# A change to a kernel

A Trainium2 kernel in Tile. Each change is traced through the code before it is run; then its result is given, and at the end why.

## The inputs

From the reference program:

~~~python
D_MODEL = 1024
BATCH = 1
SEQ = 1024
DEPTH = 2
HEAD_DIM = 64
N_A_LAYERS = DEPTH // 2
N_B_LAYERS = DEPTH - N_A_LAYERS
MEM_LEN = 256
MEM_HEADS = 4
MEM_W = MEM_HEADS * HEAD_DIM
CONV_W = D_MODEL - MEM_W
CONV_K = 31
NSA_HEADS = (D_MODEL - MEM_W) // HEAD_DIM
NSA_W = NSA_HEADS * HEAD_DIM
NSA_KV_GROUPS = 2
HEADS_PER_GROUP = NSA_HEADS // NSA_KV_GROUPS
CMP_L = 32
CMP_STRIDE = 16
CMP_HID = 256
SEL_L = 64
N_SEL = 16
WIN = 512
Q_BLOCK = 128
D_FF = 4 * D_MODEL
KV_W = 6 * NSA_KV_GROUPS * HEAD_DIM
A_IN_W = 2 * CONV_W + MEM_W
B_IN_W = NSA_W + MEM_W + 3 * NSA_HEADS
kernel_name = 'yoco_conformer_nsa_hybrid'
_drawn_inputs = setup_inputs
def setup_inputs(seed: int = 0) -> dict:
    key = jax.random.key(seed)
    ks = iter(jax.random.split(key, 32))
    def w(shape, fan_in):
        return jax.random.normal(next(ks), shape, jnp.float32) * fan_in ** -0.5
    def gain(shape):
        return 1.0 + 0.1 * jax.random.normal(next(ks), shape, jnp.float32)
    def bias(shape):
        return 0.01 * jax.random.normal(next(ks), shape, jnp.float32)
    return {
        'x': jax.random.normal(next(ks), (BATCH, SEQ, D_MODEL), jnp.float32),
        'mem': jax.random.normal(next(ks), (BATCH, MEM_LEN, D_MODEL), jnp.float32),
        'norm_mix_g': gain((DEPTH, D_MODEL)),
        'norm_mlp_g': gain((DEPTH, D_MODEL)),
        'mem_norm_g': gain((D_MODEL,)),
        'w_mem_kv': w((DEPTH, D_MODEL, 2 * MEM_W), D_MODEL),
        'mem_q_norm_g': gain((DEPTH, HEAD_DIM)),
        'mem_k_norm_g': gain((DEPTH, HEAD_DIM)),
        'w_out': w((DEPTH, D_MODEL, D_MODEL), D_MODEL),
        'w_mlp_in': w((DEPTH, D_MODEL, D_FF), D_MODEL),
        'w_mlp_out': w((DEPTH, D_FF, D_MODEL), D_FF),
        'a_w_in': w((N_A_LAYERS, D_MODEL, A_IN_W), D_MODEL),
        'a_b_glu': bias((N_A_LAYERS, 2 * CONV_W)),
        'a_dw': w((N_A_LAYERS, CONV_K, CONV_W), CONV_K),
        'a_dw_b': bias((N_A_LAYERS, CONV_W)),
        'a_ln_g': gain((N_A_LAYERS, CONV_W)),
        'a_ln_b': bias((N_A_LAYERS, CONV_W)),
        'b_w_in': w((N_B_LAYERS, D_MODEL, B_IN_W), D_MODEL),
        'b_gate_b': bias((N_B_LAYERS, 3 * NSA_HEADS)),
        'b_q_norm_g': gain((N_B_LAYERS, HEAD_DIM)),
        'kv_norm_g': gain((D_MODEL,)),
        'w_kv': w((D_MODEL, KV_W), D_MODEL),
        'k_norm_g': gain((3, HEAD_DIM)),
        'cmp_pe_k': 0.1 * jax.random.normal(next(ks), (CMP_L, HEAD_DIM), jnp.float32),
        'cmp_pe_v': 0.1 * jax.random.normal(next(ks), (CMP_L, HEAD_DIM), jnp.float32),
        'cmp_w1_k': w((CMP_L * HEAD_DIM, CMP_HID), CMP_L * HEAD_DIM),
        'cmp_w2_k': w((CMP_HID, HEAD_DIM), CMP_HID),
        'cmp_w1_v': w((CMP_L * HEAD_DIM, CMP_HID), CMP_L * HEAD_DIM),
        'cmp_w2_v': w((CMP_HID, HEAD_DIM), CMP_HID),
    }
def setup_inputs(seed=0):
    import zlib
    import numpy as np
    out = dict(_drawn_inputs(seed))
    spreads = {}
    factors = {'mem_norm_g': 6.467,
     'mem_q_norm_g': 8.0,
     'mem_k_norm_g': 8.0,
     'a_b_glu': 8.0,
     'a_dw_b': 5.399,
     'a_ln_b': 8.0,
     'b_gate_b': 28.633,
     'b_q_norm_g': 8.0,
     'kv_norm_g': 3.464,
     'k_norm_g': 8.0,
     'cmp_pe_k': 8.0,
     'cmp_pe_v': 3.608}
    for name, (base, spread) in spreads.items():
        noise = np.random.default_rng([zlib.crc32(name.encode()), seed]).standard_normal(out[name].shape)
        drawn = base * np.exp(spread * noise) if base else spread * noise
        out[name] = __import__('jax').numpy.asarray(drawn.astype(out[name].dtype))
    for name, factor in factors.items():
        out[name] = (out[name] * factor).astype(out[name].dtype)
    return out
~~~

## The kernel

This version passes the check below. Parts that the changes do not touch are left out, as marked.

~~~python
import heapq
from contextlib import ExitStack
import concourse.bass as bass
import concourse.tile as tile
from concourse import mybir
from concourse.masks import make_identity
F32 = mybir.dt.float32
F32R = mybir.dt.float32r
I32 = mybir.dt.int32
AF = mybir.ActivationFunctionType
ALU = mybir.AluOpType
AX = mybir.AxisListType
MIXORD1 = (0, 1, 2, 3, 6, 7, 4, 5)
NHID = 6
# ... lines 15 to 26 stand in the diff
P = 128
KT = 8
HF = 512
NEG = -1e30
C_MIX0, C_MIX1, C_MLP0, C_MLP1, C_KV, C_MEM = 0, 8, 16, 24, 32, 40
C_BGLU, C_LNG, C_LNB, C_PEK, C_PEV, C_DWB = 48, 60, 66, 72, 88, 104
NCOLS = 110
R_MK, R_KN, R_GB = 0, 128, 320
NROWS, NQ = 356, 192
class K:
    def __init__(self):
        self.now = 0.0
        self.queue = []
        self.seq = 0
        self.running = False
    def pe(self, ns):
        self.now += ns
        if not self.running:
            self.run(self.now)
    def run(self, until):
        self.running = True
        while self.queue and self.queue[0][0] <= until:
            t, _, gen = heapq.heappop(self.queue)
            self.now = max(self.now, t)
            wait = next(gen, None)
            if wait is not None:
                self.start(gen, wait)
        self.running = False
    def start(self, gen, wait=0.0):
        self.seq += 1
        heapq.heappush(self.queue, (self.now + wait, self.seq, gen))
    def flush(self):
        self.run(float("inf"))
def mm3(k, ps, terms):
    nc = k.nc
    n = len(terms)
    for i, (lh, ll, rh, rl) in enumerate(terms):
        nc.tensor.matmul(ps, lhsT=lh, rhs=rh, start=(i == 0), stop=False)
        nc.tensor.matmul(ps, lhsT=lh, rhs=rl, start=False, stop=False)
        nc.tensor.matmul(ps, lhsT=ll, rhs=rh, start=False, stop=(i == n - 1))
    return 3 * n * ps.shape[-1] / 2.4
# ... lines 68 to 76 left out
def weight(k, src, scales=None, pool=None, raw=None):
    nc = k.nc
    n = src.shape[-1]
# ... lines 80 to 94 left out
def weights(k, src, n, pool=None):
    out = []
    for a in range(0, src.shape[-1], 512):
        hl = weight(k, src[:, a:min(a + 512, src.shape[-1])], pool=pool)
        out += [hl[:, :, j:j + n] for j in range(0, hl.shape[-1], n)]
    return out
def sq_add(k, acc, xk, first, eng=None):
# ... lines 102 to 104 left out
    else:
        sq = k.tmp.tile([P, HF], F32, tag="sq", name="sq", bufs=2)
        nc.scalar.activation(sq, xk, AF.Square)
        (eng or nc.gpsimd).tensor_tensor(acc, acc, sq, op=ALU.add)
def col_stats(k, parts, n, eps, ps=None):
# ... lines 110 to 112 left out
    for i, a in enumerate(parts):
        for j in range(4):
            nc.tensor.matmul(ps[:, j:j + 1], lhsT=a[:, j * P:(j + 1) * P], rhs=k.ones[:, 0:1],
                             start=(i == 0 and j == 0), stop=(i == len(parts) - 1 and j == 3))
    r = k.tmp.tile([P, 4], F32, tag="nr", name="nr", bufs=2)
# ... lines 118 to 127 left out
def norm_steps(k, act, x, parts, gcol, lo=None):
    nc = k.nc
    d = col_stats(k, parts, 1024, 1e-6)
    yield 5000
    r = col_bcast(k, d)
    for kt in range(KT):
        h = k.tmp.tile([P, HF], F32, tag="sq", name="h", bufs=2)
# ... lines 135 to 140 left out
def head_norm(k, pool, dst, src, nh, grow, eng=None):
    nc = k.nc
    n = src.shape[0]
# ... lines 144 to 146 left out
    nc.vector.tensor_reduce(m, sq.rearrange("p (h d) -> p h d", d=64), axis=AX.X, op=ALU.add)
# ... lines 148 to 150 left out
    d3 = dst.rearrange("p (h d) -> p h d", d=64)
    g3 = grow if len(grow.shape) == 3 else grow[:, None, :].to_broadcast([n, nh, 64])
    nc.vector.tensor_mul(d3, s3, r[:, :, None].to_broadcast([n, nh, 64]))
    (eng or nc.vector).tensor_tensor(d3, d3, g3, op=ALU.mult)
def key_stack(k, pool, kn, nh):
    n = kn.shape[0]
# ... lines 157 to 159 left out
def put_keys(k, khl, dst):
    nc = k.nc
    n, nh = khl.shape[0], khl.shape[1]
# ... lines 163 to 165 left out
    nc.scalar.activation(dst, ps, AF.Copy)
# ... lines 167 to 178 left out
def mem_kv(k, mp, zp, kv0, kv1, kvd, room):
    nc = k.nc
    mh = []
    for i in range(2):
        raw = mp.tile([P, 1024], F32, tag="mraw", name="mraw", bufs=2)
        nc.sync.dma_start(raw, k.i["memT"][i])
        for j in range(2):
            t = k.hid.tile([P, 2, 2, 256], F32R, tag="hid", name="mh", bufs=4)
            for kk in range(2):
# ... lines 188 to 193 left out
                mh.append(t[:, :, kk])
    raws = []
    for i in range(4):
        raws.append(room(i))
        nc.sync.dma_start(raws[i], k.i["w_mem_kv"][0, i])
    yield
    ms, rm, t2 = (zp.tile([P, 2], F32, name=n) for n in ("ms", "rm", "t2"))
# ... lines 201 to 213 left out
    def put(l, tt, ps, KS, V):
        kv = zp.tile([P, HF], F32, tag="kv", name="kv", bufs=2)
        nc.scalar.activation(kv, ps, AF.Copy, scale=rm[:, tt:tt + 1])
        split(nc, V[:, tt, :, 0:64], V[:, tt, :, 64:128], kv[:, 256:].rearrange("p (h d) -> p h d", d=64))
        kn = zp.tile([P, 256], F32, tag="kn", name="kn", bufs=1)
        head_norm(k, zp, kn, kv[:, :256], 4, k.rows[:, R_MK + 64 * l:R_MK + 64 * l + 64])
        khl = key_stack(k, zp, kn, 4)
# ... lines 221 to 236 left out
    nc.sync.dma_start(kvd[:, 0:1024], KS.rearrange("p h t -> p (h t)").bitcast(F32))
    nc.sync.dma_start(kvd[:, 1024:2048], V.rearrange("p t h d -> p (t h d)").bitcast(F32))
    yield
def mem_queries(k, pool, h, mq):
# ... lines 241 to 248 left out
    queries(k, pool, [(slice(2 * b, 2 * b + 2), pss[b]) for b in range(2)], by_pair(mq), k.mqg[:, 0])
def mem_attention(k, mp, q, kv, bufs, dst, tag):
    nc = k.nc
    KS, V = kv
# ... lines 253 to 255 left out
    def values(h, cp, pt):
# ... lines 257 to 259 left out
                nc.tensor.transpose(T[:, kt, c], pt[:, c, kt * P:(kt + 1) * P], k.ident)
        PT = []
        for kt in range(2):
            PT.append(mp.tile([P, 2, 256], F32R, tag="acc", name="PT", bufs=b3))
            split(nc, PT[kt][:, 0], PT[kt][:, 1], T[:, kt].rearrange("p c t -> p (c t)"))
        k.pe(430)
        yield 1300
        O = bank("ps_o")[:, :256]
        for kt in range(2):
            nc.tensor.matmul(O, lhsT=V[:, kt, h], rhs=PT[kt][:, 0], start=(kt == 0), stop=False)
            nc.tensor.matmul(O, lhsT=V[:, kt, h], rhs=PT[kt][:, 1], start=False, stop=(kt == 1))
        ev = mp.tile([64, 2, 256], F32, tag="sq", name="ev", bufs=2)
        nc.scalar.activation(ev[:, 0], O[64:128], AF.Copy)
        nc.vector.tensor_add(ev[:, 1], O[0:64], ev[:, 0])
        nc.sync.dma_start(dst(h, cp), ev[:, 1])
        k.pe(430)
    for cp in range(2):
        for h in range(4):
            Q = query_stack(k, mp, bank("ps_q"), q[:, cp, h], "sq", b1)
            k.pe(214)
            yield 1200
            S = bank("ps_s").rearrange("p (c m) -> p c m", c=2)
            for c in range(2):
                for x in range(2):
                    nc.tensor.matmul(S[:, c], lhsT=Q[:, x, c * P:(c + 1) * P], rhs=KS[:, h], start=(x == 0), stop=(x == 1))
            nm = mp.tile([P, 2], F32, tag="nm2", name="nm", bufs=2)
            ls = mp.tile([P, 2], F32, tag="ls2", name="ls", bufs=2)
            nc.vector.tensor_reduce(nm, S, axis=AX.X, op=ALU.max, negate=True)
            pt = mp.tile([P, 2, 256], F32, tag="a", name="pt", bufs=b2)
            for c in range(2):
                nc.scalar.activation(pt[:, c], S[:, c], AF.Exp, bias=nm[:, c:c + 1], accum_out=ls[:, c:c + 1])
            nc.vector.reciprocal(ls, ls)
            if NRM == 0:
                nc.gpsimd.tensor_tensor(pt, pt, ls[:, :, None].to_broadcast([P, 2, 256]), op=ALU.mult)
            for c in range(2):
                if NRM == 1:
                    nc.scalar.activation(pt[:, c], pt[:, c], AF.Copy, scale=ls[:, c:c + 1])
                if NRM == 2:
                    nc.vector.tensor_scalar(pt[:, c], pt[:, c], ls[:, c:c + 1], None, op0=ALU.mult)
            k.pe(430)
# ... lines 300 to 305 stand in the diff
            raw = act[kt][:, 1].bitcast(F32)
        else:
            raw = pool.tile([P, HF], F32, tag=tag, name="mix", bufs=bufs)
        k.nc.sync.dma_start(raw, src[:, kt])
        split(k.nc, act[kt][:, 0], act[kt][:, 1], raw)
def w_out(k, l, mix, x, resid, order, between=None):
    nc = k.nc
    acc = []
    parts = ((order[:6],), (order[6:],)) if between else ((order[:4], order[4:]),)
    for part in parts:
        if between and part == parts[1]:
            between()
# ... lines 318 to 324 stand in the diff
                    rs.append(x[o + i])
                ps.append(k.psum.tile([P, HF], F32, tag=k.tag, name="ps_wo", bufs=k.nps))
            for kts in part:
                lo = min(kts)
                w = [weights(k, k.i["w_out"][l, o + i][:, P * lo:P * (lo + len(kts))], P) for i in range(WG)]
                for kt in kts:
                    for i in range(WG):
                        wh, wl = (w[i][kt - lo][:, x] for x in range(2))
                        nc.tensor.matmul(ps[i], lhsT=wh, rhs=mix[kt][:, 0], start=kt == part[0][0], stop=False)
                        nc.tensor.matmul(ps[i], lhsT=wh, rhs=mix[kt][:, 1], start=False, stop=False)
                        nc.tensor.matmul(ps[i], lhsT=wl, rhs=mix[kt][:, 0], start=False, stop=kt == part[-1][-1])
            for i in range(WG):
                nc.vector.tensor_add(x[o + i], ps[i], rs[i])
                if part == parts[-1]:
                    if not acc:
                        acc.append(k.tmp.tile([P, HF], F32, tag="acc", name="acc", bufs=2))
                    sq_add(k, acc[0], x[o + i], o + i == 0, nc.vector if o + i > 5 else None)
                    if between:
                        w_scale(k, l, mix[order[o + i]], x[o + i], o + i)
            k.pe(3 * sum(map(len, part)) * WG * HF / 2.4)
    if not between:
        for o in range(KT):
            w_scale(k, l, mix[order[o]], x[o], o)
    return inv_rms(k, acc[0])
def w_scale(k, l, a, x, o):
    nc = k.nc
    g = k.cols[:, (C_MLP0, C_MLP1)[l] + o:][:, 0:1]
    nc.scalar.activation(a[:, 0], x, AF.Copy, scale=g)
    nc.vector.scalar_tensor_tensor(a[:, 1], x, g, a[:, 0].bitcast(F32), op0=ALU.mult, op1=ALU.subtract)
def inv_rms(k, acc):
    ps = k.psum.tile([P, HF], F32, tag=k.tag, name="ps_n", bufs=k.nps)
    d = col_stats(k, [acc], 1024, 1e-6, ps)
    yield None
    r = k.rpool.tile([P, HF], F32, tag="diag", name="r", bufs=1)
    k.nc.scalar.activation(r, col_bcast(k, d, ps), AF.Copy)
    yield r
def mlp(k, l, x, act, rms, after, order, held=0):
    nc = k.nc
    h = [act[kt] for kt in order]
    NC = 16
    marks, r = [], []
    def proj_in(c):
        hs = []
        both = c == 0 and k.nps == 4
        for js in ((0, 1),) if both else ((0,), (1,)):
# ... lines 370 to 383 left out
            for p_ in ps:
                hs.append(k.hid.tile([P, 2, HF], F32R, tag="hid", name="hid", bufs=4))
                a = k.tmp.tile([P, HF], F32, tag="a", name="a", bufs=2)
# ... lines 387 to 390 left out
        marks.append((m, k.last_lo))
# ... lines 392 to 410 left out
class Feed:
    def __init__(self, k, steps, total, weight):
        self.tc, self.steps, self.total, self.weight, self.done, self.at = k.tc, steps, total, weight, 0, 0
    def __call__(self, mark, w):
        self.at += w
        with self.tc.issue_after(mark.ins):
# ... lines 417 to 420 left out
def hidden(k, l, c, j, act, order, r, rms, dst, done):
# ... lines 422 to 437 left out
    a = dst()
# ... lines 439 to 443 left out
class Seven:
    G = 2
    def __init__(self, k, l, x, act, orders, p1, more, slot, hd, cut):
        self.k, self.l, self.x, self.act, self.orders = k, l, x, act, orders
        self.p1, self.more, self.slot, self.hd, self.cut = p1, more, slot, hd, cut
        self.count, self.r, self.marks, self.ring, self.first = 0, ([], []), [], {"b": 0, "w": 0}, True
    def wout(self, c, j, oh):
        return self.k.i["w_mlp_out"][self.l, 2 * c + j][:, oh * 512:oh * 512 + 512]
    def leaf(self):
        self.count += 1
        n = self.count % NHID
        p, b = (self.k.hid, 4) if n < 4 else (self.more, NHID - 4)
        return p.tile([P, 2, HF], F32R, tag="hid", name="leaf", bufs=b)
    def tile(self, c, j, hf, rms, hs):
        k, nc = self.k, self.k.nc
        def done(a):
            if c in self.cut:
                nc.sync.dma_start(self.hd[c, j], a)
            hs.append(self.leaf())
            _, m = split(nc, hs[-1][:, 0], hs[-1][:, 1], a)
            self.marks.append((m, k.last_lo))
        return hidden(k, self.l, c, j, self.act[hf], self.orders[hf], self.r[hf], rms,
                      lambda: k.tmp.tile([P, HF], F32, tag="a", name="a", bufs=2), done)
# ... lines 467 to 475 left out
    def outs(self, cs, hf, hs, after=None):
# ... lines 477 to 496 left out
    def plain(self, groups, hf, rms, after=None):
# ... lines 498 to 508 left out
    def pairs(self, cs, rms):
        k = self.k
        out = []
        for c in cs:
# ... lines 513 to 516 left out
            out.append(t)
        return out
    def late(self, pool, psum, cs, b2, chains, after, sizes, kept=None):
        k, nc, x, slot = self.k, self.k.nc, self.x, self.slot
        add, sub = ALU.add, ALU.subtract
        def tile(tag):
            return pool.tile([P, HF], F32, tag=tag, name=tag, bufs=sizes[tag])
        ops = []
        for c, t in zip(cs, b2):
# ... lines 526 to 545 left out
            ops.append({6: (a11, t2), 7: (a21, b12), 4: (a22, b21), 5: (s1, b11), 3: (a12, b22)})
        for chain in chains:
            ps = [psum.tile([P, HF], F32, tag="mm", name="ps_mo", bufs=6) for _ in range(4)]
            for z, (p, hf, o) in enumerate(chain):
                ws, bs = [], []
                for op in ops:
                    ws.append(slot(self.ring["w"] % 4, [P, 2, HF], F32R, "wl"))
                    self.ring["w"] += 1
                    split(nc, ws[-1][:, 0], ws[-1][:, 1], op[p][0], nc.gpsimd)
                    bs.append(self.leaf())
# ... lines 556 to 559 left out
                        for q, (u, v) in enumerate(((0, 0), (0, 1), (1, 0))):
                            nc.tensor.matmul(ps[i], lhsT=ws[y][:, u, m], rhs=bs[y][:, v], start=z + y + q == 0,
                                             stop=y == self.G - 1 and q == 2, skip_group_check=z > 0)
                    nc.vector.tensor_add(x[hf][o + i], x[hf][o + i], ps[i])
                    if after:
                        after(p, i)
                k.pe(12 * self.G * HF / 2.4)
    def add_p1(self, i):
        for hf, o in ((0, i), (0, i + 4), (1, i), (1, i + 4)):
            self.k.nc.gpsimd.tensor_tensor(self.x[hf][o], self.x[hf][o], self.p1[i], op=ALU.add)
    def lates(self, pool, psum, groups, rms, chains, after, sizes, kept=None):
        cur = self.pairs(groups[0], rms)
        for g, cs in enumerate(groups):
            last = g + 1 == len(groups)
            nxt = None if last else self.pairs(groups[g + 1], rms)
            self.late(pool, psum, cs, cur, chains, after if last else None, sizes, kept)
            if 0 < g < 5:
                self.add_p1(g - 1)
            cur = nxt
CHAINS = (((6, 1, 0), (7, 1, 4), (4, 0, 4)), ((5, 1, 4), (3, 1, 0)))
def conv(k, i, v, taps, out, csum, pool, nd):
    nc = k.nc
    more = None
    acc = k.psum.tile([P, HF], F32, tag="ca", name="ca", bufs=1)
    for lag in range(31):
        src, w = v[:, 32 - lag:32 - lag + HF], taps[:, i, lag:lag + 1]
        if lag == 0:
            nc.vector.tensor_scalar(acc, src, w, k.cols[:, C_DWB + i:C_DWB + i + 1], op0=ALU.mult, op1=ALU.add)
        elif lag < nd:
            nc.vector.scalar_tensor_tensor(out if lag == 30 else acc, src, w, acc, op0=ALU.mult, op1=ALU.add)
        elif lag == nd:
            more = pool.tile([P, HF], F32, tag="cmore", name="cmore", bufs=1)
            nc.scalar.activation(more, src, AF.Copy, scale=w)
        else:
            pr = pool.tile([P, HF], F32, tag="cprod", name="cprod", bufs=2)
            nc.scalar.activation(pr, src, AF.Copy, scale=w)
            nc.gpsimd.tensor_tensor(more, more, pr, op=ALU.add)
    if more is not None:
        nc.vector.tensor_add(out, acc, more)
    if i == 0:
# ... lines 600 to 613 stand in the diff
            for part in range(2):
                ps = k.psum.tile([P, HF], F32, tag="s", name="ps_a", bufs=3)
                k.pe(mm3(k, ps, [(w[part][kt][:, 0], w[part][kt][:, 1], h[hf][kt][:, 0], h[hf][kt][:, 1]) for kt in range(KT)]))
                nc.scalar.activation((a, ps)[part], ps, (AF.Identity, AF.Tanh)[part],
                                     bias=k.bgh[:, 6 * part + i:6 * part + i + 1], scale=0.5)
            nc.vector.scalar_tensor_tensor(v, ps, 1.0, a, op0=ALU.add, op1=ALU.mult)
        def first(i, pr):
            ws[i] = [weights(k, k.i["a_w"][part * 6 + i], P, pr if part and i else None) for part in range(2)]
            vA = ep.tile([P, 32 + HF], F32, tag="vA", name="vA", bufs=3)
            nc.gpsimd.memset(vA[:, 0:32], 0.0)
            half(i, 0, ws[i], vA[:, 32:])
            return vA
        ws = {}
        with tc.tile_pool(name="xfront", bufs=1, side="right") as xp:
            def load(hf):
                x, acc = [], [xp.tile([P, HF], F32, tag="facc", name="facc", bufs=4) for _ in range(2)]
                for kt in range(KT):
                    x.append(xp.tile([P, HF], F32, tag="x", name="x", bufs=15))
                    nc.sync.dma_start(x[kt], k.i["x"][hf, :, kt])
                    if kt < 2:
                        nc.scalar.activation(acc[kt], x[kt], AF.Square)
                        continue
                    sq = xp.tile([P, HF], F32, tag="fsq", name="fsq", bufs=2)
                    nc.scalar.activation(sq, x[kt], AF.Square)
                    j = 1 if kt in (3, 6) else 0
                    (nc.gpsimd if j else nc.vector).tensor_tensor(acc[j], acc[j], sq, op=ALU.add)
                return norm_steps(k, h[hf], x, acc, C_MIX0, lo=nc.gpsimd)
            na = load(0)
            mkv = mem_kv(k, xp, zp, kv, lambda: (mqp.tile([P, 4, 256], F32R, tag="mq0", name="KS1", bufs=2),
                                                 mqp.tile([P, 2, 4, P], F32R, tag="mq0", name="V1", bufs=2)), kvd, room)
            next(mkv)
            next(na)
            nc.sync.dma_start(k.rows, k.i["rows"][:, NQ:].to_broadcast([P, NROWS]))
            qg = k.mqg.rearrange("p l d -> p (l d)")
            nc.sync.dma_start(qg, k.i["rows"][:, :NQ].to_broadcast([P, NQ]))
            nc.vector.tensor_scalar(qg, qg, 0.125, None, op0=ALU.mult)
            next(na, None)
            next(mkv)
            h[1].extend(act_b())
            vA0 = first(0, None)
            nb = load(1)
            next(nb)
            next(nb, None)
            next(mkv)
            k.flush()
        vB, cvs, csum, taps = later()
        pr = left.enter_context(tc.tile_pool(name="pair", bufs=1, side="right"))
        nc.sync.dma_start(taps, k.i["taps"].rearrange("p (i l) -> p i l", i=6))
        def taps_of(i, vA):
            nc.gpsimd.tensor_copy(vB[i][:, 0:32], vA[:, HF:])
            conv(k, i, vA, taps, cvs[i], csum, ep, NDVE)
        k.lo_eng = nc.gpsimd
        taps_of(0, vA0)
        for what, i in zip(ORDER[::2], map(int, ORDER[1::2])):
            if what == "F":
                last = finish(cvs, csum)
                with tc.high_priority():
                    next(last)
            elif what == "G":
                with tc.high_priority():
                    marks = next(last)
            elif what == "N":
                with ExitStack() as after:
                    for m in marks:
                        after.enter_context(tc.issue_after(m.ins))
                    next(mqs, None)
                nc.sync.dma_start(m0d[:, 0:1024], mq.rearrange("p a h f -> p (a h f)"))
            elif what == "M":
                mq = mqp.tile([P, 2, 4, P], F32, tag="mq", name="mq0", bufs=1 + (MQB == 2))
                mqs = mem_queries(k, pr, h[i], mq)
                next(mqs)
# ... lines 685 to 695 stand in the diff
                half(i, 1, ws[i], vB[i][:, 32:])
        k.flush()
def mem_dst(mixd, hf):
    return lambda h, cp: mixd[hf, (h % 2) * 64:(h % 2) * 64 + 64, 6 + h // 2, cp * 256:cp * 256 + 256]
def conv_norm(k, mix, cvs, csum, early, order):
    nc = k.nc
    ps = k.psum.tile([P, HF], F32, tag=k.tag, name="ps_mu", bufs=k.nps)
    for n, t in enumerate((csum, cvs[5])):
        nc.tensor.matmul(ps, lhsT=k.ones, rhs=t, start=n == 0, stop=n == 1)
    acc = k.psum.tile([P, HF], F32, tag="ca", name="csq", bufs=1)
    for n, i in enumerate(order):
        c = cvs[i]
        nc.vector.scalar_tensor_tensor(c, ps, -1.0 / 768, c, op0=ALU.mult, op1=ALU.add)
        if n == 0:
            mark = nc.scalar.activation(acc, c, AF.Square)
            continue
        t = k.tmp.tile([P, HF], F32, tag="a", name="csq", bufs=2)
        mark = nc.scalar.activation(t, c, AF.Square)
        nc.vector.tensor_add(csum if n == 5 else acc, acc, t)
    d = col_stats(k, [csum], 768, 1e-5)
    r = col_bcast(k, d)
    k.marks = [mark] if early else []
    yield
    for n, i in enumerate(order):
        c, g, b = cvs[i], k.lngh[:, i:i + 1], k.lnbh[:, i:i + 1]
        nc.vector.scalar_tensor_tensor(c, r, g, c, op0=ALU.mult, op1=ALU.mult)
        z = k.tmp.tile([P, HF], F32, tag="sq", name="z", bufs=2)
        if ZP:
            nc.gpsimd.tensor_scalar(z, c, b, None, op0=ALU.add)
        else:
            nc.scalar.activation(z, c, AF.Identity, bias=b)
        t = k.tmp.tile([P, HF], F32, tag="a", name="t", bufs=2)
        nc.scalar.activation(t, c, AF.Tanh, bias=b)
        nc.vector.scalar_tensor_tensor(t, t, 1.0, z, op0=ALU.add, op1=ALU.mult)
        a, b = split(nc, mix[i][:, 0], mix[i][:, 1], t, nc.gpsimd if n in LOP else None)
        k.marks += [a, b] if n > 3 else []
def proj(k, h, srcs, scol, n=256):
    nc = k.nc
    per = 512 // n
    pss = [k.psum.tile([P, HF], F32, tag="a", name="ps_tok", bufs=4) for _ in range(4 // per)]
    kt = 0
    for src in srcs:
        parts = src.shape[-1] // n
        hl = weight(k, src, [k.cols[:, scol + kt + j:scol + kt + j + 1] for j in range(parts)])
        for c in range(4):
# ... lines 741 to 743 left out
            for j in range(parts):
# ... lines 745 to 749 left out
        kt += parts
# ... lines 751 to 757 left out
def queries(k, pool, pss, dst, g):
    nc = k.nc
    m = pool.tile([P, 16], F32, tag="hm", name="hm", bufs=2)
    for cs, ps in pss:
        n, c = cs.stop - cs.start, cs.start % 2
        nc.scalar.activation(dst[cs.start // 2][:, c:c + n], ps.rearrange("p (c h d) -> p c h d", c=n, d=64), AF.Copy)
        nc.scalar.activation(ps, ps, AF.Square)
        nc.vector.tensor_reduce(m[:, 4 * cs.start:4 * cs.stop], ps.rearrange("p (h d) -> p h d", d=64), axis=AX.X,
                                op=ALU.add)
    r = head_scale(k, pool, m, 16, pss[0][1])
    for b, d4 in enumerate(dst):
# ... lines 769 to 771 left out
def by_pair(mq):
    return [mq[:, a].rearrange("p h (c d) -> p c h d", c=2) for a in range(2)]
# ... lines 774 to 886 left out
def kv_tok(k, h, hf, cp, b, Kd, Vd):
# ... lines 888 to 892 left out
    for i in range(2):
# ... lines 894 to 897 left out
        nc.vector.tensor_reduce(m[:, 4 * i:4 * i + 4].rearrange("p (c g) -> p c g", c=2), p5[:, :, 1], axis=AX.X, op=ALU.add)
# ... lines 899 to 933 left out
def nsa(k, pool, psum, hf, q, mq, gate, KcS, Vc, masks, Kd, Vd, kvd, pslot, mem_dst, out, feed):
# ... lines 935 to 947 left out
    def mem_query(cp, h, *_):
        return query_stack(k, pool, bank(), mq[:, cp, h], "Q", 2)
# ... lines 950 to 952 left out
    def mem_scores(Q, cp, h, KS, V):
# ... lines 954 to 959 left out
        nc.vector.tensor_reduce(nm, S, axis=AX.X, op=ALU.max, negate=True)
# ... lines 961 to 965 left out
        return [(pt[:, :, kt * P:(kt + 1) * P], V[:, kt, h]) for kt in range(2)], False, mem_dst(h, cp)
    def scores(Q, c, g, j, KS, V):
# ... lines 968 to 978 left out
        if hf == 0:
# ... lines 980 to 982 left out
            parts = [(Sp[:, :, :Ws], r[:, 1]), (Wp[:, :, :Ww], r[:, 2])]
# ... lines 984 to 989 left out
        else:
# ... lines 991 to 997 left out
            parts = [(Sa, f[:, 0]), (Sb[:, :, :Ws - HF], r[:, 1]), (Wp, f[:, 1]), (sm[:, :, 0:P], r[:, 2])]
# ... lines 999 to 1004 left out
        for i in range(2):
            for chunk in chunks:
                ps = bank()
                at, mms, where = 0, [], []
                for keys, pieces in chunk:
                    b = at
                    for piece in pieces:
                        where.append((b, piece))
                        b += piece[0]
                    out_ = ps[:, at:b]
                    if len(keys.shape) == 3:
# ... lines 1016 to 1020 left out
                for a, (w, dst, mask, ix) in where:
                    if dst is None:
                        continue
                    m, s = nm[:, ix, i:i + 1], ps[:, a:a + w]
                    if mask is None:
                        nc.vector.tensor_reduce(m, s, axis=AX.X, op=ALU.max, negate=True)
# ... lines 1027 to 1030 left out
                    nc.scalar.activation(dst[:, i, 0:w], s, AF.Exp, bias=m, scale=1.0 if mask is None else -1.0, accum_out=l)
# ... lines 1032 to 1037 left out
        elif c == 0:
# ... lines 1039 to 1046 left out
        for t, sc in parts:
            nc.gpsimd.tensor_tensor(t, t, sc[:, :, None].to_broadcast([P, 2, t.shape[-1]]), op=ALU.mult)
# ... lines 1049 to 1052 left out
    def values(blocks, twice, dst):
        O = psum.tile([P, HF], F32, tag="o", name="ps_o", bufs=1)[:, :256]
        first = True
        for x in range(0, len(blocks), 2):
# ... lines 1057 to 1065 left out
            PT = pool.tile([P, 2, 512], F32R, tag="PT", name="PT", bufs=NPT)
# ... lines 1067 to 1084 left out
        nc.sync.dma_start(dst, ev.rearrange("p (i t) -> p i t", i=2) if twice else ev)
    def units():
        KS = pool.tile([P, 4, 256], F32R, tag="KS", name="KSm", bufs=1)
        V = pool.tile([P, 2, 4, P], F32R, tag="V", name="Vm", bufs=1)
        nc.sync.dma_start(KS.bitcast(F32), kvd[:, 0:1024].rearrange("p (h t) -> p h t", h=4))
        nc.sync.dma_start(V.bitcast(F32), kvd[:, 1024:2048].rearrange("p (t h d) -> p t h d", t=2, h=4))
# ... lines 1091 to 1115 left out
def attention(k, hf, x, acc, act, slot, pslot, gate, KcS, Vc, hTA, tail, masks, mixd, kvd, Kd, Vd, between):
    nc, tc, ins = k.nc, k.tc, k.i
    h = act
    with tc.tile_pool(name=f"psa{hf}", bufs=1, space=bass.MemoryType.PSUM) as k.psum, \
            tc.tile_pool(name=f"lay2{hf}", bufs=1, side="right") as lay, \
            tc.tile_pool(name=f"wa{hf}", bufs=1, side="right") as k.wpool:
        lay.tile([P, 40], F32, name="lay2")
        with tc.tile_pool(name=f"na{hf}", bufs=1, side="right") as k.tmp:
            k.start(norm_steps(k, h, x, [acc], None))
            k.flush()
        with tc.tile_pool(name=f"pa{hf}", bufs=1, side="right") as cp:
            steps = cmp_kv(k, cp, h, hf, slot, KcS, Vc, hTA, tail)
            next(steps)
            mq = slot(3, [P, 2, 4, P], F32, "mq")
            pss = proj(k, h, [ins["b_wm"][:, kt * 292:kt * 292 + 292] for kt in range(KT)], C_MIX1, 292)
# ... lines 1131 to 1135 left out
            queries(k, cp, [(cs, ps[:, :256]) for cs, ps in pss], by_pair(mq), k.mqg[:, 1])
# ... lines 1137 to 1143 left out
            for j in range(3):
                queries(k, cp, proj(k, h, [ins["b_wq"][j, i] for i in range(4)], C_MIX1),
                        [q[j][:, 2 * a:2 * a + 2].rearrange("p c (h d) -> p c h d", d=64) for a in range(2)], k.mqg[:, 2])
    feed = between()
    with tc.tile_pool(name=f"lay4{hf}", bufs=1, side="right") as lay, \
            tc.tile_pool(name=f"nsa{hf}", bufs=1, side="right") as pool, \
            tc.tile_pool(name=f"psn{hf}", bufs=1, space=bass.MemoryType.PSUM) as psum:
        lay.tile([P, 40], F32, name="lay4")
        nsa(k, pool, psum, hf, q, mq, gate, KcS[hf], Vc[hf], masks, Kd, Vd, kvd, pslot, mem_dst(mixd, hf), mixd[hf], feed)
def build(tc, ins, out):
    nc = tc.nc
    k = K()
    k.nc, k.tc, k.i = nc, tc, ins
    k.nraw, k.nhl, k.tag, k.lo_eng = NRAW, NHL, "mm", nc.gpsimd
    def pool(es, name, side="left"):
        return es.enter_context(tc.tile_pool(name=name, bufs=1, side=side))
    def lay(es, size, name, side="left"):
        if size:
            pool(es, name, side).tile([P, size // 4], F32, name=name)
    def psum_pool(name):
        return tc.tile_pool(name=name, bufs=1, space=bass.MemoryType.PSUM)
    with ExitStack() as es:
        cp = pool(es, "const")
        dram = es.enter_context(tc.tile_pool(name="scr", bufs=1, space=bass.MemoryType.DRAM))
        k.cols = cp.tile([P, NCOLS], F32, name="cols")
        k.rows = cp.tile([P, NROWS], F32, name="rows")
        nc.sync.dma_start(k.cols, ins["cols"])
# ... lines 1171 to 1179 left out
        xs = dram.tile([2, P, KT, HF], F32, name="xs")
        mixd = dram.tile([2, P, KT, HF], F32, name="mixd")
        kvd = dram.tile([P, 2048], F32, name="kvd")
        Kd = dram.tile([P, 2, 2, 1024], F32, name="Kd")
        Vd = dram.tile([P, 2, 2, 8, P], F32, name="Vd")
        k.wpool = pool(es, "w")
        k.hid = pool(es, "hid")
        k.tmp = pool(es, "tmp")
        k.rpool = k.tmp
        lay(es, 832, "lay0")
        ap = pool(es, "act")
        def act_tiles(hf):
            return [ap.tile([P, 2, HF], F32R, tag=f"act{hf}{kt}", name=f"act{hf}{kt}", bufs=1) for kt in range(KT)]
        def slots(p, name):
            return lambda j, shape, dtype, nm: p.tile(shape, dtype, tag=f"{name}{j}", name=nm, bufs=1)
        pslot = [slots(ap, f"act{hf}") for hf in range(2)]
        act = [act_tiles(0), []]
        rest, cv = ExitStack(), ExitStack()
        def conv_out(hf):
            cp = pool(cv, f"cv{hf}", "right")
            return [cp.tile([P, HF], F32, name=f"conv{hf}{i}") for i in range(6)], cp.tile([P, HF], F32, name=f"csum{hf}")
        def later():
            rp = pool(rest, "vB", "right")
            kept.append([rp.tile([P, 32 + HF], F32, name=f"vB{i}") for i in range(6)])
            kept.extend(conv_out(0))
            kept.append(rp.tile([P, 6, 31], F32, name="taps"))
            return kept
        kept = []
        k.nps = 4
        psA = ExitStack()
        k.psum = psA.enter_context(psum_pool("ps0"))
        kl = K()
        kl.__dict__.update({n: v for n, v in k.__dict__.items() if n not in ("now", "queue", "seq", "running")})
        kl.tag, kl.nps = "s", 3
        def finish_conv(hf, cvs, csum):
            steps = conv_norm(kl, act[hf], cvs, csum, hf == 0, [i for i in (MIXORD0, MIXORD)[hf] if i < 6])
            next(steps)
            yield
            if hf == 1:
# ... lines 1219 to 1226 stand in the diff
        gate = late.tile([P, 8, 36], F32, name="gate")
        KcS = [late.tile([P, 2, 64], F32R, name=f"KcS{v}") for v in range(2)]
        Vc = [late.tile([P, 2, P], F32R, name=f"Vc{v}") for v in range(2)]
        hTA = late.tile([P, 2, 64], F32, name="hTA")
        tail = late.tile([P, 4, 8], F32, name="tail")
        masks = (late.tile([P, 5 * P], F32, name="edge"), late.tile([P, 8, 64], F32, name="cm"))
        lay(es, 768, "lay1")
        xp = pool(es, "x")
        xslot = [slots(xp, f"x{hf}") for hf in range(2)]
        def x_tiles(hf):
            ts = [xslot[hf](j, [P, 2, HF], F32, f"x{hf}{j}") for j in range(4)]
            return [ts[kt // 2][:, kt % 2] for kt in range(KT)]
        x = [x_tiles(0)]
        def acc_tile(kk):
            return kk.tmp.tile([P, HF], F32, tag="acc", name="acc", bufs=2)
        k.lo_eng = nc.gpsimd
        def after0(hf, acc):
            def after(o):
                if o == 0:
                    acc.append(acc_tile(k))
                nc.sync.dma_start(xs[hf, :, o], x[hf][o])
                sq_add(k, acc[0], x[hf][o], o == 0)
            return after
        ka = K()
        ka.nc, ka.tc, ka.i = nc, tc, ins
        ka.cols, ka.rows, ka.ident, ka.ones = k.cols, k.rows, k.ident, k.ones
        ka.mqg, ka.kng = k.mqg, k.kng
# ... lines 1254 to 1272 stand in the diff
        marks = next(rest0)
        k.flush()
        x.append(x_tiles(1))
        nsa_masks(k, *masks)
        nc.gpsimd.tensor_scalar(KcS[0][:, :, 32:64], k.ident[:, 0:64].rearrange("p (a b) -> p a b", a=2), 0.0, None,
                                op0=ALU.mult)
        for i in range(6):
            with tc.issue_after(marks[MB[i]][0].ins), tc.issue_after(marks[MB[i]][1].ins):
                conv(k, i, vB[i], taps, cvs[i], csum, None, NDVEB)
        with tc.high_priority():
            with tc.tile_pool(name="ln1", bufs=1, side="right") as kl.tmp:
                list(finish_conv(1, cvs, csum))
            cv.close()
            rest.close()
            with tc.tile_pool(name="wo", bufs=1, side="right") as kl.wpool:
                kl.tmp, kl.rpool, kl.lo_eng, kl.nraw, kl.nhl = k.tmp, k.tmp, k.lo_eng, NRAW, NHL
                r = iter(list(w_out(kl, 0, act[1], x[1], ins["x"][1], MIXORD)))
        list(rest0)
        psA.close()
        k.psum = es.enter_context(psum_pool("ps2"))
        k.nps = 2
        def attend(hf, acc, between):
            attention(ka, hf, x[hf], acc, act[hf], xslot[hf], pslot[hf], gate, KcS, Vc, hTA, tail, masks, mixd, kvd, Kd,
                      Vd, between)
        attend(0, acc[0], lambda: None)
        acc = []
        list(mlp(k, 0, x[1], act[1], r, after0(1, acc), MIXORD))
        k.flush()
        hd = dram.tile([16, 2, P, HF], F32, name="hd")
        groups = [(c, c + 1) for c in range(0, 16, 2)]
        m1 = Seven(k, 1, x, act, (MIXORD, MIXORD1), None, pool(es, "hid2"), pslot[0], hd, range(16))
        feed = []
        def between():
            act[0], x[0] = act_tiles(0), x_tiles(0)
            load_mix(k, act[0], mixd[0], MIXORD, k.wpool, "raw", k.nraw)
            rms0 = w_out(k, 1, act[0], x[0], xs[0], MIXORD)
            m1.p1 = [k.tmp.tile([P, HF], F32, tag="acc" if i < 2 else "sq", name="p1", bufs=2) for i in range(4)]
            todo = m1.plain(groups, 0, rms0)
            feed.append(Feed(k, todo, 16 * 72 - 48, 8 * MEMHOP + 156 * HOP))
# ... lines 1312 to 1314 left out
        attend(1, acc[0], between)
# ... lines 1316 to 1318 left out
        ps3 = es.enter_context(psum_pool("ps3"))
        with tc.tile_pool(name="wb", bufs=1, side="right") as wb:
            ka.psum, ka.wpool, ka.tmp, ka.tag, ka.nps = ps3, k.wpool, wb, "mm", 6
            ka.nraw, ka.nhl = NRAW, NHL
            load_mix(ka, act[1], mixd[1], MIXORD1)
            rms1 = iter(list(w_out(ka, 1, act[1], x[1], xs[1], MIXORD1)))
# ... lines 1325 to 1329 left out
        k.flush()
def pack(inputs):
# ... lines 1332 to 1334 left out
    def kin(w):
        n = w.shape[1] // 128
        return c(w.reshape(8, 128, n, 128).transpose(2, 1, 0, 3).reshape(n, 128, 1024))
    def ktok(w, per):
        n = w.shape[1]
# ... lines 1340 to 1355 left out
    return {
# ... lines 1357 to 1361 left out
        "w_out": np.stack([kin(g["w_out"][l]) for l in range(L)]),
# ... lines 1363 to 1371 left out
def kernel(**inputs):
# ... lines 1373 to 1376 left out
    arrays, ins = {}, {}
    for name, a in pack(inputs).items():
        arrays[f"in_{name}_dram"] = a
        ins[name] = nc.dram_tensor(f"in_{name}_dram", a.shape, mybir.dt.from_np(a.dtype), kind="ExternalInput").ap()
    out = nc.dram_tensor("out_0_dram", (2, P, KT, HF), F32, kind="ExternalOutput").ap()
    with tile.TileContext(nc, schedule_with_timeline_sim=True) as tc:
        build(tc, ins, out)
# ... lines 1384 to 1386 left out
~~~

## The check

Each version is built for the chip and then run in the instruction-level simulator with its race detector on. The run must end, and the outputs must be finite and agree with the reference within bounds. A version can fail by a data race, a semaphore race, a deadlock, NaN or inf, wrong values, a read of memory that it has not written, or a refusal by the build. The simulator fills memory that was never written with NaN and refuses most reads of bytes that still belong to an earlier tile. Tile gives a tile its slot at its first write; tiles of one tag take their slots in the order in which the code first writes them, while other ready work may be reordered; a deadlock over slots is found when the kernel is built. The race detector takes semaphore waits and drains, with what follows from them, as order. Queue order serves between TensorE's matmuls and transposes, except in the row-tile case below; on another engine it does not order a compute instruction's write after an earlier compute instruction's read, whatever the distance. It also counts as data races, when nothing orders them, two engines on one PSUM bank and 32-partition quadrant, reads included; two matmuls from different row tiles of one tiling mode into one bank and quadrant; and two Pool instructions in which different Q7 cores both read or both write the same 16 partitions, the cores being counted from each operand's start partition. A wait on an engine's compute instruction covers its earlier compute instructions. Most reads of SBUF or PSUM bytes last written under another tensor's name are refused, padding included.

## Change 1, to the kernel above

~~~diff
--- before.py
+++ after.py
@@ -15,12 +15,13 @@
 NRAW, NHL, NRAWA, NHLA, NPT = 3, 5, 3, 4, 3
 NDVE, NDVEB, MAPOS = 22, 31, 1
 NRM = 1
+LAYX = 0
 ZP, LOP = 0, (1, 3, 5)
 WG = 2
 MIXORD = (4, 5, 6, 7, 0, 1, 2, 3)
 MIXORD0 = (0, 1, 2, 3, 4, 5, 6, 7)
 SUBP = (0, 2)
-ORDER = "B0A1M0B1A2A3B2A4B3A5B4B5F0M1Z0G0N1"
+ORDER = "B0A1M0B1A2A3B2A4B3A5Z0B4B5F0G0X0M1N1Y0"
 MQB, HELD = 2, 2
 HOP, MEMHOP, AHEAD = 1, 3, 192
 MB = (1, 3, 4, 6, 8, 9)
@@ -300,6 +301,18 @@
             k.start(values(h, cp, pt), 4000)
             yield 1700
     yield 6000
+class Halves:
+    def __init__(self, k):
+        self.k, self.n = k, {}
+    def tile(self, shape, dtype, tag, name, bufs):
+        if tag in ("nm2", "ls2"):
+            return self.k.tmp.tile(shape, dtype, tag=tag, name=name, bufs=bufs)
+        if name not in self.n:
+            self.n[name] = [self.k.hid.tile([P, 2, HF], F32R, tag="hid", name=name, bufs=4), 0]
+        t, i = self.n[name]
+        self.n[name][1] += 1
+        t = t[:shape[0], i % 2].rearrange("p (a f) -> p a f", a=2)
+        return t if dtype == F32R else t.bitcast(F32)
 def load_mix(k, act, src, kts, pool=None, tag="raw", bufs=2):
     for kt in kts:
         if pool is None:
@@ -318,7 +331,10 @@
         for o in range(0, KT, WG):
             rs, ps = [], []
             for i in range(WG):
-                if part == parts[0]:
+                if between and part == parts[0]:
+                    rs.append(x[o + i])
+                    nc.sync.dma_start(rs[i], resid[:, o + i])
+                elif part == parts[0]:
                     rs.append(k.tmp.tile([P, HF], F32, tag="a", name="rs", bufs=2))
                     nc.sync.dma_start(rs[i], resid[:, o + i])
                 else:
@@ -600,14 +616,16 @@
         nc.gpsimd.tensor_copy(csum, out)
     elif i < 5:
         nc.gpsimd.tensor_tensor(csum, csum, out, op=ALU.add)
-def layer0(k, act, later, finish, kvd, m0d, room, act_b):
+def layer0(k, act, later, finish, dst, kvd, m0d, room, act_b):
     nc, tc = k.nc, k.tc
     h = act
     with ExitStack() as left:
+        ep = left.enter_context(tc.tile_pool(name="early", bufs=1, side="left"))
+        zp = left.enter_context(tc.tile_pool(name="mkvz", bufs=1, side="left"))
+        if LAYX:
+            left.enter_context(tc.tile_pool(name="layx", bufs=1, side="left")).tile([P, LAYX // 4], F32, name="layx")
         lp = left.enter_context(tc.tile_pool(name="mkv0", bufs=1, side="left"))
         kv = (lp.tile([P, 4, 256], F32R, name="KS0"), lp.tile([P, 2, 4, P], F32R, name="V0"))
-        ep = left.enter_context(tc.tile_pool(name="early", bufs=1, side="left"))
-        zp = left.enter_context(tc.tile_pool(name="mkvz", bufs=1, side="left"))
         mqp = left.enter_context(tc.tile_pool(name="mq0", bufs=1, side="left"))
         def half(i, hf, w, v):
             a = ep.tile([P, HF], F32, tag="glu", name="glu", bufs=1)
@@ -685,11 +703,15 @@
                 if i == 1:
                     continue
                 next(mqs, None)
-                nc.sync.dma_start(m0d[:, 3072:4096], mq.rearrange("p a h f -> p (a h f)"))
+                mq0 = mq
                 nc.sync.dma_start(m0d[:, 1024:2048], kv[0].rearrange("p h t -> p (h t)").bitcast(F32))
                 nc.sync.dma_start(m0d[:, 2048:3072], kv[1].rearrange("p t h d -> p (t h d)").bitcast(F32))
             elif what == "Z":
                 next(mkv)
+            elif what == "X":
+                k.start(mem_attention(k, Halves(k), mq0, kv, (2, 2, 2, 1), dst, "s"))
+            elif what == "Y":
+                k.flush()
             elif what == "A":
                 taps_of(i, first(i, pr))
             else:
@@ -1219,8 +1241,8 @@
                 load_mix(k, act[hf], mixd[hf], (6, 7), kl.tmp, "a", 2)
             next(steps, None)
             yield kl.marks
-        m0d = dram.tile([P, 4096], F32, name="m0d")
-        layer0(k, act, later, lambda *a: finish_conv(0, *a), kvd, m0d,
+        m0d = dram.tile([P, 3072], F32, name="m0d")
+        layer0(k, act, later, lambda *a: finish_conv(0, *a), mem_dst(mixd, 0), kvd, m0d,
                lambda i: pslot[1](4 + i, [P, 2 * HF], F32, "mkvw"), lambda: act_tiles(1))
         vB, cvs, csum, taps = kept
         late = pool(es, "late")
@@ -1254,19 +1276,14 @@
         ka.lo_eng = nc.vector
         ka.nraw, ka.nhl, ka.tag, ka.nps, ka.nc_, ka.nt_ = NRAWA, NHLA, "a", 4, 3, 2
         cv.close()
+        r = w_out(k, 0, act[0], x[0], ins["x"][0], MIXORD0,
+                  lambda: load_mix(k, act[0], mixd[0], (6, 7), k.tmp, "a", 2))
         cvs, csum = conv_out(1)
-        mqA = xslot[1](3, [P, 2, 4, P], F32, "mqA")
         mq = xslot[1](0, [P, 2, 4, P], F32, "mqB")
         kv = (xslot[1](1, [P, 4, 256], F32R, "KS0B"), xslot[1](2, [P, 2, 4, P], F32R, "V0B"))
         nc.sync.dma_start(mq, m0d[:, 0:1024].rearrange("p (a h f) -> p a h f", a=2, h=4))
         nc.sync.dma_start(kv[0].bitcast(F32), m0d[:, 1024:2048].rearrange("p (h t) -> p h t", h=4))
         nc.sync.dma_start(kv[1].bitcast(F32), m0d[:, 2048:3072].rearrange("p (t h d) -> p t h d", t=2, h=4))
-        nc.sync.dma_start(mqA, m0d[:, 3072:4096].rearrange("p (a h f) -> p a h f", a=2, h=4))
-        k.start(mem_attention(k, k.tmp, mqA, kv, (2, 2, 2, 1), mem_dst(mixd, 0), "s"), 0)
-        def mem_tiles():
-            k.flush()
-            load_mix(k, act[0], mixd[0], (6, 7), k.tmp, "a", 2)
-        r = w_out(k, 0, act[0], x[0], ins["x"][0], MIXORD0, mem_tiles)
         k.start(mem_attention(k, k.tmp, mq, kv, (2, 2, 2, 1), mem_dst(mixd, 1), "s"), 20000)
         acc = []
         rest0 = mlp(k, 0, x[0], act[0], r, after0(0, acc), MIXORD0, HELD)
~~~

### Trace

1. The diff, hunk by hunk.
   - Constants: `LAYX = 0` is new. `ORDER` moves `Z0` between `A5` and `B4`, moves `G0` directly after `F0`, and adds `X0` and `Y0`.
   - `Halves`: a stand-in pool that gives half-views of `k.hid` tiles (tag `hid`, 4 slots). Tags `nm2` and `ls2` go to `k.tmp`.
   - `w_out`: with `between`, part 0 loads the residual straight into `x[o + i]` instead of a `k.tmp` tile of tag `a`.
   - `layer0`: a new `dst` argument, and left pools in the order `early`, `mkvz`, `mkv0`, `mq0`.
   - `M0` keeps `mq0 = mq` in place of the DMA to `m0d[:, 3072:4096]`. `X` starts the attention and `Y` flushes.
   - `build`: `m0d` shrinks to 3072 columns; `mqA`, its start and `mem_tiles` go; `w_out` runs before `conv_out(1)`.

2. New order: B0 A1 M0 B1 A2 A3 B2 A4 B3 A5 Z0 B4 B5 F0 G0 X0 M1 N1 Y0. `N` needs `marks`, which `G` sets earlier. `G` needs `last`, set by `F`. `X` needs `mq0`, set at `M0`; `M1` takes `continue` before `mq0 = mq` and cannot replace it. Every name is bound before use.

3. Does `M1` overwrite the queries that `X` reads? `mq` has `bufs=1 + (MQB == 2)`, which is 2. `M0` takes one slot and `M1` the other, and there is no third. `mq0` stays live until the flush at `Y`, inside the life of `mqp`.

4. Are `kv[0]` and `kv[1]` written before `X`? `M0` already dumps both to `m0d`, long before `X`, and neither that dump nor its place changes. The bytes sit in `mkv0`, open until `left` closes after the loop. Changing the left pools' order adds no bytes, and `LAYX` is 0, so no spacer is allocated.

5. `Halves` shapes. The `pt` request is `[P, 2, 256]` F32: `t[:128, i % 2]` is `[128, 512]`, rearranged to `[128, 2, 256]` and bitcast. `PT` is the same in F32R without a bitcast. `ev` is `[64, 2, 256]` from 64 partitions; both halves `ev[:, 0]` and `ev[:, 1]` are written before the DMA reads `ev[:, 1]`. For `Q`, the body of `query_stack` is left out; its use `Q[:, x, c * P:(c + 1) * P]` with x and c in 0..1 fits `[P, 2, 256]`. Each slot holds 4096 bytes, the existing `hid` size, so no space grows.

6. Slots of `hid`: names `Q`, `pt`, `PT`, `ev` make four tiles, exactly `bufs=4`. Who held them? `mh` took all four in `mem_kv`. If the last `mem_kv` step still reads `mh`, that is `Z`, which now precedes `X` in program order. The new tiles' first writes wait for those reads and nothing earlier waits on the new tiles. The MLP's `hid` tiles come after `Y`. No cycle appears here.

7. Can a half be rewritten before its reader has been emitted? A rotating pool gives a fresh tile, while here the same half returns at the second next request, so emission order decides values. Let unit 0 push `values` at T+4000 and yield 1700.
   - Q of unit 1 comes at T+1700, S of unit 1 at T+3114, which pushes its `values` at T+7544.
   - `values` 0 transposes at T+4000 (the reads of `pt` half 0) and its O matmuls come at T+5730.
   - Q of unit 2 comes at T+5244, and `pt` half 0 is next written near T+6658, after those reads.
   - `PT` halves 0 and 1 are rewritten at T+7544, after T+5730.
   - The last unit, 7, has no successor; the flush emits its values.
   In steady flow every reader is emitted before the rewriter, and Tile then orders the write after the read.

8. Could a large `k.pe` between steps break that? `values` 0 and `values` 1 would both have to be pending at a large jump that starts in the window T+3544 to T+4000. Only `M1` and `N1` call out between `X` and `Y`. A projection of 512 tokens by 256 columns costs 4 × 8 × 3 × 256 / 2.4, about 10240 ns. As one call it emits only the first Q, since the next step lands at N+1414, beyond `until`. As four calls of 2560 it emits Q0, S0, Q1, then S1 with `values` 0. The rest comes from the flush, which jumps nowhere. The calls' real grain is in lines left out, but these splits keep the order.

9. PSUM: `X` uses tag `s` of `ps0`, the same open pool and tag that the removed call used. `finish_conv(0)` also uses `s` through `kl`, and its broadcast `r` is read in the `G` step, now before `X`. The readers precede the new first writes in the code. Tile adds the bank waits.

10. `Z0` earlier: `ws[4]` and `ws[5]` are outstanding during `Z`, where formerly neither was. Part 0 of each lies in `k.wpool`; part 1 lies in `pr`. Does `Z` ask for enough weight slots to stall? `NHL` is 5, so one remains; what `Z` loads is in lines left out. B4 and B5 do not read anything `Z` writes, so they can run and release slots if `Z` waits on a weight slot. No printed line closes a cycle.

11. `w_out` in place: the DMA fills `x[o + i]`, then `nc.vector.tensor_add(x[o + i], ps[i], rs[i])` has `rs[i]` equal to `x[o + i]`. Output and input coincide exactly, with one PSUM input, and part 1 uses this same form. Part 0 writes every `x[0..7]` first, so part 1 and `sq_add` read finished values. Only the layer 0, half 0 call passes `between`. The `x` pool opens after layer 0's left pools have closed, so the DMA waits on their releases.

12. Removed waits: `mem_tiles` flushed before `load_mix`. Now `Y` has flushed inside `layer0`, so all eight `nc.sync.dma_start(dst(h, cp), ev[:, 1])` precede `load_mix(k, act[0], mixd[0], (6, 7), ...)`. They cover tiles 6 + h // 2, both 64-partition halves and both 256-column halves: everything read. `mixd` is a Tile DRAM tile, so the read waits on the writes.

13. `m0d`: the reads are 0:1024 (written by `N1`), 1024:2048 and 2048:3072 (written by `M0`). All fit in 3072 columns. `conv_out(1)` still follows `cv.close()`, and `w_out` opens no pool between them. The half 1 attention starts after `w_out`, as before.

14. Weighing: nothing found fails. The riskiest new access is the reuse of the `PT` and `pt` halves, closed by `k.start(values(h, cp, pt), 4000)` against the 1700 and 1200 yields. The residual doubt is a slot stall at the moved `Z0`, whose body is unseen. The forecast is a pass.

Verdict before the run: it passes the check (chance of passing: 72 in 100).

### Result

The version passed the check.

## Why change 1 passed

A near version produced NaN or inf:

~~~text
NonfiniteError: mixd_74 has 65536 nan elements, 100%
~~~

From that version to this one:

~~~diff
--- before.py
+++ after.py
@@ -22,5 +22,5 @@
 MIXORD0 = (0, 1, 2, 3, 4, 5, 6, 7)
 SUBP = (0, 2)
-ORDER = "B0A1M0B1A2A3B2A4B3A5B4B5F0M1Z0G0N1"
+ORDER = "B0A1M0B1A2A3B2A4B3A5Z0B4B5F0G0X0M1N1Y0"
 MQB, HELD = 2, 2
 HOP, MEMHOP, AHEAD = 1, 3, 192
~~~

The place easiest to break is the read `load_mix(k, act[0], mixd[0], (6, 7), k.tmp, "a", 2)`. The change deletes from `build` both the `k.start(mem_attention(...))` for half 0 and the `k.flush()` in `mem_tiles`, so that attention, the only printed writer of columns 6 and 7 of `mixd[0]` ahead of that load (`nsa` writes them again later, in layer 1), now exists only in the `X` branch of `layer0`. That branch runs only if the string holds an X. The new `ORDER` ends `F0G0X0M1N1Y0`: X starts it, Y flushes it, and all eight `nc.sync.dma_start(dst(h, cp), ev[:, 1])` precede the load.

The near version keeps everything else but has the old `ORDER`, with no X or Y. Nothing starts the half 0 attention, and `load_mix` still fetches. One `src[:, kt]` is 128 × 512 = 65536 elements; the message reports 65536 NaN, 100%, on `mixd_74`. That is a whole column never written, likely the first one, 6. The deciding rule is the check's: memory never written holds NaN. In the kernel before the change the old `ORDER` was safe because `build` itself started that attention on `mqA`.

The `Halves` views are a second risk; the pass shows no wrong values from them in simulation.

On a chip. No chip run of this version is shown, and a pass in the simulator leaves that open.

The trace in hindsight. Step 12 decided it, with step 2: the eight stores through `mem_dst` come before the load of tiles 6 and 7, which is exactly what the near version lacks. The trace did not add that X is now the only start of that attention. 

The result settles the doubt in step 10, whether the moved `Z0` would stall on weight slots: the build found no deadlock. It also settles, for the simulator, the emission order in steps 7 and 8. Step 5 on `query_stack`, step 6 on the name it gives its tile, step 8 on the grain of the `M1` and `N1` calls, and step 10 on what `Z` loads rested on left-out lines.

To carry over. When a change moves the start of deferred work out of straight code into a branch chosen by a schedule string, check that the string holds that letter and a flush before the first read of what the work writes.
